# A change to a kernel

A Trainium2 kernel in raw Bass. Each change is traced through the code before it is run; then its result is given, and at the end why.

## The inputs

From the reference program:

~~~python
D_MODEL = 1024
BATCH = 1
SEQ = 128
DEPTH = 1
DEC_BATCH = 1
DEC_SEQ = 512
PAST_LEN = 128
GRID_W = 64
D_MIX = D_MODEL
GLA_HEADS = 4
GLA_WIDTH = D_MIX // 2
GLA_DV = GLA_WIDTH // GLA_HEADS
GLA_DK = GLA_DV // 2
GLA_LOWRANK = 16
GLA_GATE_NORM = 16.0
GLA_CHUNK = 64
SGU_WIDTH = D_MIX - GLA_WIDTH
SGU_GROUPS = 4
SGU_CH = SGU_WIDTH // SGU_GROUPS
SGU_CHUNK = 128
N_EXPERTS = 16
EC_CAPACITY_FACTOR = 2
D_EXPERT = 2048
EPS = 1e-6
QK_W = GLA_HEADS * GLA_DK
OFF_Q = 0
OFF_K = OFF_Q + QK_W
OFF_V = OFF_K + QK_W
OFF_G = OFF_V + GLA_WIDTH
OFF_AF = OFF_G + GLA_WIDTH
OFF_AB = OFF_AF + GLA_LOWRANK
OFF_U = OFF_AB + GLA_LOWRANK
OFF_SV = OFF_U + SGU_WIDTH
D_IN = OFF_SV + SGU_WIDTH
kernel_name = "hybrid_gla_sgu_ecmoe_diffusion_step"
_drawn_inputs = setup_inputs
def setup_inputs(seed: int = 0) -> dict:
    key = jax.random.key(seed)
    ks = jax.random.split(key, 32)
    f32 = jnp.float32
    nrm = lambda i, shape, s: jax.random.normal(ks[i], shape, f32) * s
    st_shape = (DEC_BATCH, DEPTH, GLA_HEADS, GLA_DK, GLA_DV)
    return {
        "x_prompt": nrm(0, (BATCH, SEQ, D_MODEL), 1.0),
        "x_sample": nrm(1, (DEC_BATCH, DEC_SEQ, D_MODEL), 1.0),
        "state_gla_fwd": nrm(2, st_shape, 0.5),
        "state_gla_bwd": nrm(3, st_shape, 0.5),
        "c": nrm(4, (DEC_BATCH, D_MODEL), 1.0),
        "c_ctx": nrm(5, (D_MODEL,), 1.0),
        "ada_w": nrm(6, (DEPTH, D_MODEL, 6 * D_MODEL), 0.5 * D_MODEL ** -0.5),
        "ada_b": nrm(7, (DEPTH, 6 * D_MODEL), 0.02),
        "norm1_w": 1.0 + nrm(8, (DEPTH, D_MODEL), 0.02),
        "w_in": nrm(9, (DEPTH, D_MODEL, D_IN), D_MODEL ** -0.5),
        "gla_wa2_f": nrm(10, (DEPTH, GLA_LOWRANK, QK_W), GLA_LOWRANK ** -0.5),
        "gla_ba_f": nrm(11, (DEPTH, QK_W), 0.1),
        "gla_wa2_b": nrm(12, (DEPTH, GLA_LOWRANK, QK_W), GLA_LOWRANK ** -0.5),
        "gla_ba_b": nrm(13, (DEPTH, QK_W), 0.1),
        "gla_norm_w": 1.0 + nrm(14, (DEPTH, GLA_DV), 0.02),
        "sgu_norm_w": 1.0 + nrm(15, (DEPTH, SGU_WIDTH), 0.02),
        "sgu_ws": nrm(16, (DEPTH, SGU_GROUPS, SGU_CHUNK, SGU_CHUNK), SGU_CHUNK ** -0.5),
        "sgu_bs": 1.0 + nrm(17, (DEPTH, SGU_GROUPS, SGU_CHUNK), 0.02),
        "w_out": nrm(18, (DEPTH, D_MIX, D_MODEL), D_MIX ** -0.5),
        "norm2_w": 1.0 + nrm(19, (DEPTH, D_MODEL), 0.02),
        "router_w": nrm(20, (DEPTH, D_MODEL, N_EXPERTS), D_MODEL ** -0.5),
        "exp_w1": nrm(21, (DEPTH, N_EXPERTS, D_MODEL, D_EXPERT), D_MODEL ** -0.5),
        "exp_w3": nrm(22, (DEPTH, N_EXPERTS, D_MODEL, D_EXPERT), D_MODEL ** -0.5),
        "exp_w2": nrm(23, (DEPTH, N_EXPERTS, D_EXPERT, D_MODEL), D_EXPERT ** -0.5),
        "final_norm_w": 1.0 + nrm(24, (D_MODEL,), 0.02),
    }
def setup_inputs(seed=0):
    import zlib
    import numpy as np
    out = dict(_drawn_inputs(seed))
    spreads = {}
    factors = {'state_gla_fwd': 8.0,
     'state_gla_bwd': 8.0,
     'gla_norm_w': 8.0,
     'sgu_norm_w': 8.0,
     'sgu_bs': 8.0,
     'norm2_w': 8.0,
     'final_norm_w': 2.873}
    for name, (base, spread) in spreads.items():
        noise = np.random.default_rng([zlib.crc32(name.encode()), seed]).standard_normal(out[name].shape)
        drawn = base * np.exp(spread * noise) if base else spread * noise
        out[name] = __import__('jax').numpy.asarray(drawn.astype(out[name].dtype))
    for name, factor in factors.items():
        out[name] = (out[name] * factor).astype(out[name].dtype)
    return out
~~~

## The kernel

This version passes the check below. Parts that the changes do not touch are left out, as marked.

~~~python
from contextlib import ExitStack
import numpy as np
import concourse.bass as bass
from concourse import mybir
ALU = mybir.AluOpType
ACT = mybir.ActivationFunctionType
F32 = mybir.dt.float32
I32 = mybir.dt.int32
U32 = mybir.dt.uint32
AX_X = mybir.AxisListType.X
P = 128
D = 1024
KT = D // P
SAMPLE, PROMPT = 512, 128
TILES = (SAMPLE + PROMPT) // P
ST = SAMPLE // P
TOK = SAMPLE + PROMPT
HEADS, DK, DV = 4, 64, 128
CH = 64
CHUNKS = TOK // CH
SCH = SAMPLE // CH
LOWRANK = 16
GATE_NORM = 16.0
GROUPS = 4
EXPERTS = 16
FE = 2048
CAP_S, CAP_P = 2 * SAMPLE // EXPERTS, 2 * PROMPT // EXPERTS
SLOTS = CAP_S + CAP_P
# ... lines 29 to 31 left out
COL_QK, COL_V, COL_G, COL_A, COL_U, COL_SV = 0, 512, 1024, 1536, 1568, 2080
BANKS = 8
ADA_ORDER = list(range(12))
PAIRS = KT // 2
CHUNK_F = 4096
# ... lines 37 to 43 stand in the diff
    return 4 * (kt // 2) + kt % 2
def shape_constants():
    j = np.arange(P)[:, None]
    i = np.arange(P)[None, :]
    same = (j // CH) == (i // CH)
    ident = np.eye(P, dtype=np.float32)
    fwd = (same & (j <= i)).astype(np.float32)
    bwd = (same & (j > i)).astype(np.float32)
    keep = np.broadcast_to((np.arange(TOK) % CH != 0).astype(np.float32), (P, TOK))
    table = np.concatenate([ident, fwd, bwd, keep], axis=1).astype(np.float32)
# ... lines 54 to 58 left out
    token = np.arange(SAMPLE)[None, :]
    row_of = (token // GRID_W == np.arange(SAMPLE // GRID_W)[:, None]).astype(np.float32)
    col_of = (token[:, 0:P] % GRID_W == np.arange(GRID_W)[:, None]).astype(np.float32)
    return table, np.concatenate([emb(SAMPLE // GRID_W), row_of], axis=1), np.concatenate([emb(GRID_W), col_of], axis=1)
FRONT = {("cvec",): 1, ("posC",): 4, ("posR", 0): 5, ("posR", 1): 6, ("posR", 2): 7, ("posR", 3): 0, ("vec",): 1, ("adaF", 0): 1, ("adaG", 0): 6,
         ("xT", 0): 2, ("adaF", 1): 7, ("xT", 1): 3, ("adaG", 1): 6, ("xT", 2): 4, ("xT", 3): 5, ("qkS", 0): 1, ("qkS", 1): 2, ("qkS", 2): 0,
# ... lines 65 to 71 stand in the diff
    names = list(FRONT)
    names += [("qkP",), ("wsT",)]
    names += [("aS",), ("aP",)] + [("zS", h) for h in range(HEADS)] + [("zP",)]
# ... lines 75 to 84 stand in the diff
        if t == 2:
            names += [("mix", ST)]
        names += [("o", t - 1)] + ([("logit", t - 4)] if t >= 4 else []) + [("out", t - 2, 0)]
# ... lines 88 to 101 stand in the diff
    for name in names:
        bank = FRONT.get(name, PLACED.get(name))
        if bank is None:
# ... lines 105 to 108 left out
JOB, TRUNK_IN_BANK = job_numbers()
# ... lines 110 to 115 left out
PART = 32
PADDED = 3 * PART
# ... lines 118 to 121 left out
TRUNK_CHUNKS = [(ADA[0], 0), (ADA[1], 1), (("in", COL_QK), 2), (ADA[2], "first"), (ADA[3], "second"), (ADA[4], 0), (("in", COL_V), 1),
                (ADA[5], 2), (("in", COL_G), 0), (ADA[6], 1), (ADA[7], 2), (ADA[8], 1), (("in", COL_U), 0), (("in", COL_SV), 2), (ADA[9], 1),
                (("out", 0), 0), (("out", 512), 1), (ADA[10], 2), (ADA[11], 2)]
CHUNK_OF = {c: n for n, (c, slot) in enumerate(TRUNK_CHUNKS)}
# ... lines 126 to 129 left out
    before = [i for i in range(n) if CHUNK_SLOT[i] == slot]
# ... lines 131 to 134 left out
def trunk_kernel(nc, x_prompt, x_sample, s0_f, s0_b, c, c_ctx, ada_w, ada_b, norm1_w, w_in, wa2_f, ba_f,
                 wa2_b, ba_b, gla_norm_w, sgu_norm_w, sgu_ws, sgu_bs, w_out, norm2_w, router_w, w1, w3, w2,
                 final_norm_w, table, pos_row, pos_col, y_prompt, y_sample, new_f, new_b):
    with ExitStack() as ctx:
# ... lines 139 to 144 left out
        ident = consts[:, 0:P]
# ... lines 146 to 149 left out
        vecs = sb("vecs", 96)
        vecs2 = sb("vecs2", 3 * KT)[:].rearrange("p (i k) -> p i k", i=3)
        bias_two = sb("bias_two", EXPERTS)[0:2]
# ... lines 153 to 165 left out
        hT = feat[:].rearrange("p (k n) -> p k n", k=KT)
# ... lines 167 to 171 left out
        chunk_decay = sb("chunk_decay", HEADS * CHUNKS)[:].rearrange("p (h n) -> p h n", h=HEADS)
        up = TRUNK_RING * CHUNK_F
        q = ring[:, up:up + 2560].rearrange("p (h n) -> p h n", h=HEADS)
        k = ring[:, up + 2560:up + 5120].rearrange("p (h n) -> p h n", h=HEADS)
        v = ring[:, up + 5120:up + 7680].rearrange("p (t n) -> p t n", t=TILES)
        g = ring[:, up + 7680:up + 10240].rearrange("p (t n) -> p t n", t=TILES)
        att = ring[:, up + 10240:up + 11264].rearrange("p (b h n) -> p b h n", b=2, h=HEADS)
# ... lines 179 to 181 left out
        pos_r = ring[0:SAMPLE // GRID_W, up:up + 1024]
        pos_c = ring[0:GRID_W, up + 1024:up + 1024 + 512 + P]
        both = sb("both", 15872)
# ... lines 185 to 187 left out
        states = both[:, 0:5120].rearrange("p (n h e) -> p n h e", n=CHUNKS, h=HEADS)
        xn = both[:, 0:5120].rearrange("p (t d) -> p t d", t=TILES)
        gate1_rows = both[:, 5120:7168].rearrange("p (w d) -> p w d", w=2)
        kd = both[:, 7680:10240].rearrange("p (t h d) -> p t h d", t=TILES, h=HEADS)
        a_up = both[:, 7680:8192].rearrange("p (h n) -> p h n", h=HEADS)
# ... lines 193 to 195 left out
        ws = both[:, 9216:9728].rearrange("p (g n) -> p g n", g=GROUPS)
        o_tok = both[:, 7680:8704].rearrange("p (b n) -> p b n", b=2)
        o_sq = both[:, 8704:9216]
        o_first = both[:, 7168:7680]
        out_tmp = both[:, 9216:10240].rearrange("p (b n) -> p b n", b=2)
# ... lines 201 to 223 stand in the diff
        xe_rows = both[0:SLOTS, 1536:2560]
        h_rows = both[:, 3584:5120].rearrange("p (r n) -> p r n", r=3)
        h = both[:, 5120:6656].rearrange("p (f n) -> p f n", f=FE // P)
        silu_h = both[:, 6656:7680].rearrange("p (b n) -> p b n", b=2)
        slot_tok = both[:, 7680:7696].bitcast(U32)
        slot_prob = both[:, 7712:7744].rearrange("p (i e) -> p i e", i=2)
        prob_now = both[:, 7744:7746]
        slot_out_p = both[:, 7746:7762].bitcast(U32)
        slot_first_s = both[:, 7762:7778].bitcast(U32)
        slot_first_p = both[:, 7778:7794].bitcast(U32)
        slot_quarter = both[:, 7794:7842].bitcast(U32).rearrange("p (r e) -> p r e", r=PARTS)
# ... lines 235 to 244 left out
        last_y_p = both[0:PART, 13824:14848]
        slot_half = both[:, 7842:7858].bitcast(U32)
        y_out = feat[:].rearrange("p (t d) -> p t d", t=TILES)
        y_pair = both[0:2 * PART, 14848:15872].rearrange("p (i n) -> p i n", i=2)
        def o_rows(t):
            return o_first if t == 0 else o_tok[:, t % 2, :]
# ... lines 251 to 254 left out
        def s_vn(t):
            return both[:, 7680 + 512 * t:8192 + 512 * t]
# ... lines 257 to 323 left out
        sguw_loaded = sem("sguw_loaded")
# ... lines 325 to 358 left out
        s_ready = sem("s_ready")
# ... lines 360 to 378 left out
        state_saved = sem("state_saved")
        def bank(n):
            return psum[:, n % BANKS, :]
        def wait_filled(eng, n):
            eng.wait_ge(psum_filled[n % BANKS], n // BANKS + 1)
        def wait_stored(eng, n):
            eng.wait_ge(psum_stored[n % BANKS], n // BANKS + 1)
        def wait_bank_free(pe, n):
            if n >= BANKS:
                wait_stored(pe, n - BANKS)
        def filled(ins, n):
            ins.then_inc(psum_filled[n % BANKS], 1)
        def stored(ins, n):
            ins.then_inc(psum_stored[n % BANKS], 1)
# ... lines 393 to 406 left out
        def wait_trunk_chunk(pe, n):
            slot = CHUNK_SLOT[n]
            if slot in EXTRA:
                pe.wait_ge(extra_loaded[slot], 16)
                return extra[slot].rearrange("p (k n) -> p k n", k=KT)
            pe.wait_ge(slot_loaded[slot], 16 * loads_up_to(n))
            return chunk(slot).rearrange("p (k n) -> p k n", k=KT)
# ... lines 414 to 417 left out
        def wait_trunk_chunk_read(sp, n):
            name, col = TRUNK_CHUNKS[n][0]
            if name == "ada" and col == 0:
                wait_filled(sp, JOB["adaF", 1])
            elif name == "ada" and col // 512 in SUMMED:
                sp.wait_ge(ada_step, 2 * KT * (col // 512 - 3))
            elif name == "ada":
# ... lines 425 to 431 stand in the diff
        def wait_expert_chunk_read(sp, m, expert):
            back, m = (1, m + EXPERT_LOADS) if m < 0 else (0, m)
# ... lines 434 to 444 left out
        ada_k = ada_w[0].rearrange("(k p) n -> p k n", p=P)
        in_k = w_in[0].rearrange("(k p) n -> p k n", p=P)
# ... lines 447 to 453 stand in the diff
        def _(sp):
            sp.dma_start(pos_c, pos_col).then_inc(pos_loaded, 16)
# ... lines 456 to 458 left out
            qk_slot = chunk(CHUNK_SLOT[CHUNK_OF["in", COL_QK]]).rearrange("p (k n) -> p k n", k=KT)
# ... lines 460 to 473 left out
            def load_expert_chunk(m, expert):
                slot = EXPERT_SLOT[m % RING]
                if m < 8:
                    which, k2 = EXPERT_CHUNKS[m]
                    src = (w1, w3)[which][0, bass.ds(expert, 1)].rearrange("a (p k) n -> p (a k) n", p=P)[:, 2 * k2:2 * k2 + 2, :]
                    dst = chunk(slot).rearrange("p (k n) -> p k n", k=2)
                else:
                    src = w2[0, bass.ds(expert, 1)].rearrange("a (p k) n -> p (a k) n", p=P)[:, (m - 8) * 4:(m - 8) * 4 + 4, :]
                    dst = chunk(slot).rearrange("p (k n) -> p k n", k=4)
                sp.dma_start(dst, src).then_inc(slot_loaded[slot], 16)
            for n, ((name, col), slot) in enumerate(TRUNK_CHUNKS):
# ... lines 485 to 493 left out
                src = {"ada": ada_k, "in": in_k, "out": out_k}[name][:, :, col:col + 512]
                sp.dma_start(chunk(slot).rearrange("p (k n) -> p k n", k=KT), src).then_inc(slot_loaded[slot], 16)
                if n == 5:
                    sp.dma_start(consts[:, P:], table[:, P:3 * P + TOK]).then_inc(consts_loaded, 16)
# ... lines 498 to 504 left out
                if n == 14:
                    sp.wait_ge(fin_ready, 1)
                    sp.dma_start(new_f[0, 0].rearrange("h d e -> d h e"), fin[0:DK, :, :]).then_inc(state_saved, 16)
                    sp.dma_start(new_b[0, 0].rearrange("h d e -> d h e"), fin[DK:P, :, :]).then_inc(state_saved, 16)
# ... lines 509 to 533 left out
            sp.wait_ge(state_saved, 32)
            sp.wait_ge(last_saved, 32)
        @block.gpsimd
        def _(pool):
# ... lines 538 to 542 left out
            for gr in range(4):
                lo = gr * PART
                pool.dma_start(a_up[lo:lo + LOWRANK, :, 0:DK], wa2_f[0].rearrange("r (h n) -> r h n", n=DK)).then_inc(wa_loaded, 16)
                pool.dma_start(a_up[lo + LOWRANK:lo + 2 * LOWRANK, :, DK:P], wa2_b[0].rearrange("r (h n) -> r h n", n=DK))\
                    .then_inc(wa_loaded, 16)
            pool.dma_start(w_a, in_k[:, :, COL_A:COL_A + 2 * LOWRANK]).then_inc(wa_loaded, 16)
# ... lines 549 to 555 stand in the diff
                pool.dma_start(gate1_sums[0:1, w, :], ada_b[:, 128 * GATE1:128 * GATE1 + D]).then_inc(gate1_bias_loaded, 16)
            wait_filled(pool, JOB["adaR", 3])
            nc.gpsimd.memset(att, 0.0).then_inc(pool_zeroed, 1)
            pool.wait_ge(ident_loaded, 16)
            nc.gpsimd.tensor_scalar(twice_diag, ident, 1.0, None, ALU.add).then_inc(twice_diag_ready, 1)
            pool.wait_ge(twice_diag_ready, 1)
            def double_diagonal(t):
                wait_stored(pool, JOB["attF", t])
                wait_stored(pool, JOB["attB", t])
                nc.gpsimd.tensor_tensor(att[:, t % 2, :, :], att[:, t % 2, :, :], twice_diag[:, None, :].to_broadcast([P, HEADS, P]), ALU.mult)\
# ... lines 566 to 584 left out
            cols = [slice(half * 512, (half + 1) * 512) for half in range(2)]
            def prompt_gate(half):
                wait_stored(pool, JOB["out", ST, half])
                nc.gpsimd.tensor_tensor(out_tmp[:, half, :], out_tmp[:, half, :], gate1_rows[:, 1, cols[half]], ALU.mult).then_inc(residual_step, 1)
            prompt_gate(0)
            pool.wait_ge(residual_step, 1)
            nc.gpsimd.tensor_tensor(x[:, ST, cols[0]], x[:, ST, cols[0]], out_tmp[:, 0, :], ALU.add).then_inc(residual_step, 1)
            pool.wait_ge(xn2_saved, 16 * ST)
            wait_stored(pool, JOB["slotsS",])
            pool.indirect_dma_start(out=xe_rows[0:CAP_S, :], out_offset=None, in_=xn2_dram[0:SAMPLE, :],
                                    in_offset=bass.IndirectOffsetOnAxis(ap=slot_first_s[0:CAP_S, 0:1], axis=0)).then_inc(gathered, 16)
            prompt_gate(1)
            pool.wait_ge(residual_step, 3)
            nc.gpsimd.tensor_tensor(x[:, ST, cols[1]], x[:, ST, cols[1]], out_tmp[:, 1, :], ALU.add).then_inc(x1_ready, 1)
            save_rows(ST)
            pool.dma_start(final_w, final_norm_w.rearrange("(a n) -> a n", a=1).to_broadcast([P, D])).then_inc(final_loaded, 16)
# ... lines 601 to 637 left out
        def _(pe):
            def ada_product(c5, steps=range(2)):
                if c5 < PAIRS:
                    pe.wait_ge(ada_shift_loaded[c5], 16)
                w = wait_trunk_chunk(pe, CHUNK_OF["ada", 512 * c5])
# ... lines 643 to 651 left out
            def ada_first_product(half):
                pe.wait_ge(ada_first_loaded, 32)
                if half == 1:
                    pe.wait_ge(ada_second_loaded, 16)
                    wait_trunk_chunk(pe, CHUNK_OF["ada", 0])
# ... lines 657 to 673 left out
            def ada_turn(c5):
                wait_stored(pe, JOB["adaR", c5])
# ... lines 676 to 689 left out
            def project(name, col, tiles=range(TILES)):
                w = wait_trunk_chunk(pe, CHUNK_OF["in", col])
                for t in tiles:
                    n = JOB[name, t]
                    wait_bank_free(pe, n)
                    for kt in range(KT):
                        mm = nc.tensor.matmul(bank(n), hT[:, kt, t * P:(t + 1) * P], w[:, kt, :],
                                              start=(kt == 0), stop=(kt == KT - 1))
                    filled(mm, n)
# ... lines 699 to 762 left out
            wait_trunk_chunk(pe, CHUNK_OF["in", COL_QK])
# ... lines 764 to 818 left out
            for t in range(TILES):
# ... lines 820 to 824 left out
                for hd in range(HEADS):
                    for half, n in enumerate(jobs):
# ... lines 827 to 829 left out
                        if hd == HEADS - 1:
                            filled(mm, n)
            def gate2_product(half):
                pe.wait_ge(gate_pick_ready, 1)
                wait_stored(pe, JOB["adaR", 10 + half])
# ... lines 835 to 838 left out
                nc.tensor.matmul(bank(n)[0:CAP_S, :], gate_pick[:, 0:1].to_broadcast([P, CAP_S]), rows, start=True, stop=True)
                filled(nc.tensor.matmul(bank(n)[CAP_S:PADDED, :], gate_pick[:, 1:2].to_broadcast([P, PART]), rows, start=True, stop=True), n)
            def attention(t):
# ... lines 842 to 844 left out
                for hd in range(HEADS):
                    for d, n in enumerate(jobs):
                        mm = nc.tensor.matmul(bank(n)[:, hd * P:(hd + 1) * P], k[d * DK:(d + 1) * DK, hd, t * P:(t + 1) * P],
                                              q[d * DK:(d + 1) * DK, hd, t * P:(t + 1) * P], start=True, stop=True)
                        if hd == HEADS - 1:
                            filled(mm, n)
            def gla_out(t):
# ... lines 852 to 854 left out
                for hd in range(HEADS):
# ... lines 856 to 858 left out
                for hd in range(HEADS):
# ... lines 860 to 864 left out
                filled(mm, n)
            def mix_channels(t):
                n = JOB["mix", t]
# ... lines 868 to 875 stand in the diff
                for w in range(2):
                    for half in range(2):
                        n = JOB["g1", 2 * w + half]
# ... lines 879 to 888 stand in the diff
            attention(1)
            wait_stored(pe, JOB["wsT",])
            project("sv", COL_SV, [0])
            sum_rows(9)
            project("sv", COL_SV, [1])
# ... lines 894 to 896 left out
            for t in range(2, TILES):
                project("sv", COL_SV, [t])
                mix_channels(t - 1)
            def spare_products(name, at, count):
                wait_bank_free(pe, JOB[(name,) + at])
                for i in range(count):
# ... lines 903 to 924 stand in the diff
            def by_row(rows):
                return rows.rearrange("p (m k) -> p k m", k=KT)
            def route_turn(t):
                pe.wait_ge(x1_ready, t + 1)
                for half in range(2):
                    n = JOB["hT", t, half]
                    wait_bank_free(pe, n)
                    for j in range(4):
                        kt = 4 * half + j
                        mm = nc.tensor.transpose(bank(n)[:, j * P:(j + 1) * P], by_row(x[:, t, :])[:, kt, :], ident)
                    filled(mm, n)
            def route_parts(t):
                n = JOB["lgT", t]
                wait_bank_free(pe, n)
                wait_stored(pe, JOB["hT", t, 0])
                wait_stored(pe, JOB["hT", t, 1])
                for i in range(2):
                    for gr in range(4):
                        kt = 4 * i + gr
                        mm = nc.tensor.matmul(bank(n)[gr * PART:(gr + 1) * PART, 0:P], router_amp[:, kt].rearrange("p w e -> p (w e)"), h2T[:, kt, :],
                                              start=(i == 0), stop=(i == 1))
                filled(mm, n)
            def route_sum(t):
                w = 0 if t < ST else 1
                n = JOB["logit", t]
                wait_bank_free(pe, n)
                wait_stored(pe, JOB["lgT", t])
                filled(nc.tensor.matmul(bank(n)[:, 0:EXPERTS], logit_parts, group_sum[:, w * EXPERTS:(w + 1) * EXPERTS], start=True, stop=True), n)
            def route_bias_sums():
                n = JOB["bias_two",]
# ... lines 955 to 957 left out
                filled(mm, n)
            def route_bias():
                wait_stored(pe, JOB["bias_two",])
# ... lines 961 to 1047 left out
            def expert_products(expert, first=False, last=False):
# ... lines 1049 to 1082 left out
                if first:
                    behind = {(0, 0, 0): [lambda: route_parts(ST)], (0, 0, 1): [lambda: route_sum(ST)], (0, 1, 0): [lambda: gate2_product(0), prompt_probs],
# ... lines 1085 to 1144 left out
        def _(act):
# ... lines 1146 to 1150 left out
            act.dma_start(ident, table[:, 0:P]).then_inc(ident_loaded, 16)
            for row, src in vec_sources:
                act.dma_start(vec_rows[row:row + src.shape[0], 0:src.shape[1]], src).then_inc(c_loaded if row < C_ROWS else vecs_loaded, 16)
            act.dma_start(vec_rows[V_BA:V_BA + HEADS, DK:P], ba_b.rearrange("a (h n) -> (a h) n", n=DK)).then_inc(vecs_loaded, 16)
# ... lines 1155 to 1212 left out
            for m in range(5):
                n = JOB["qkS", m] if m < 4 else JOB["qkP",]
                wait_filled(act, n)
                for mm in ([m] if m < 4 else range(4)):
                    dst, scale = (q, DK ** -0.5) if mm < 2 else (k, 1.0)
                    for hh in range(2):
                        for half in range(2):
                            src = bank(n)[hh * DK:(hh + 1) * DK, :] if m < 4 else bank(n)[hh * DK:(hh + 1) * DK, mm * P:(mm + 1) * P]
# ... lines 1221 to 1231 left out
            def store_v(t):
                n = JOB["v", t]
                wait_filled(act, n)
                stored(nc.scalar.copy(v[:, t, :], bank(n)), n)
# ... lines 1236 to 1243 left out
            nc.scalar.activation(chunk_decay, stats[:, 40:80].rearrange("p (h n) -> p h n", h=HEADS), ACT.Exp,
# ... lines 1245 to 1249 left out
            for t in range(TILES):
                n = JOB["kd", t]
                wait_filled(act, n)
                stored(nc.scalar.copy(kd[:, t, :, :], bank(n).rearrange("p (h n) -> p h n", h=HEADS)), n)
            act.wait_ge(qe_ready, 1)
            act.wait_ge(ke_ready, 1)
            for ck in range(CHUNKS):
                n = JOB["ds", ck]
                wait_filled(act, n)
                src = bank(n).rearrange("p (h e) -> p h e", h=HEADS)
# ... lines 1260 to 1264 left out
                else:
                    dsts = [(slice(0, DK), fin[0:DK, :, :]), (slice(DK, P), states[DK:P, SCH, :, :])]
# ... lines 1267 to 1294 stand in the diff
            def scale_rows(t):
                act.wait_ge(x1_recip, t + 1)
                nc.scalar.activation(x1_scale[:, t:t + 1], stats[:, 97:98], ACT.Sqrt).then_inc(x1_rs, 1)
                act.wait_ge(x1_rs, t + 1)
                nc.scalar.activation(xn2[:, t, :], x[:, t, :], ACT.Copy, scale=x1_scale[:, t:t + 1]).then_inc(xn2_ready, 1)
            def o_store(t):
# ... lines 1301 to 1307 stand in the diff
            def h2_store(t):
                n = JOB["hT", t, 0]
                wait_filled(act, n)
                if t > 0:
                    wait_filled(act, JOB["lgT", t - 1])
                stored(nc.scalar.copy(h2T[:, 0:4, :], bank(n).rearrange("p (k n) -> p k n", k=4)), n)
            for t in range(TILES):
                n = JOB["sv", t]
                wait_filled(act, n)
                stored(nc.scalar.activation(s_vn(t), bank(n), ACT.Gelu_apprx_tanh), n)
# ... lines 1318 to 1338 left out
            def gate2_rows(half):
                store_ada_rows(10 + half, 11 + half)
                wait_stored(act, JOB["adaR", 10 + half])
# ... lines 1342 to 1397 left out
        def _(dve):
# ... lines 1399 to 1428 left out
            def sum_ada(c5):
# ... lines 1430 to 1437 left out
                if c5 in (8, 9):
                    wait_filled(dve, JOB["sum", 6 if c5 == 8 else 8])
# ... lines 1440 to 1575 left out
            def advance(rows, dst, src, ck):
                for hd in range(HEADS):
                    ins = nc.vector.scalar_tensor_tensor(dst[rows, hd, :], src[rows, hd, :], chunk_decay[rows, hd, ck:ck + 1],
# ... lines 1579 to 1586 left out
            def mask(t):
                for name, m in (("attF", mask_f), ("attB", mask_b)):
# ... lines 1589 to 1594 left out
                    stored(nc.vector.copy_predicated(att[:, t % 2, :, :], m[:, None, :].to_broadcast([P, HEADS, P]),
                                                     bank(n).rearrange("p (h n) -> p h n", h=HEADS)), n)
            def head_norm(t):
                ot, squares = o_rows(t), keep[:, 0:512] if t == 0 else o_sq
                wait_stored(dve, JOB["o", t])
                link(nc.vector.tensor_tensor(squares, ot, ot, ALU.mult))
                link(nc.vector.tensor_reduce(stats[:, 104:108], squares.rearrange("p (g n) -> p g n", g=HEADS), AX_X, ALU.add))
                mean_recip(stats[:, 104:108], stats[:, 104:108], DV, o_recip)
                dve.wait_ge(o_rs, t + 1)
                o3 = ot.rearrange("p (g n) -> p g n", g=HEADS)
                link(nc.vector.tensor_tensor(o3, o3, stats[:, 108:112, None].to_broadcast([P, HEADS, P]), ALU.mult))
# ... lines 1606 to 1608 left out
            mask(0)
            mask(1)
# ... lines 1611 to 1623 stand in the diff
                                                    vecs2[:, 0, :, None].to_broadcast([P, KT, 2]), ALU.add, ALU.mult))
                dve.wait_ge(router_loaded, 16)
                for w in range(2):
                    ins = nc.vector.tensor_tensor(router_amp[:, :, w, :], router, amp2[:, :, w:w + 1].to_broadcast([P, KT, EXPERTS]), ALU.mult)
                ins.then_inc(router_amp_ready, 1)
            dve.wait_ge(sguw_loaded, 16)
            for t in range(TILES):
                wait_stored(dve, JOB["sv", t])
                sv = s_vn(t)
                link(nc.vector.tensor_tensor(sgu_sq, sv, sv, ALU.mult))
                link(nc.vector.tensor_reduce(stats[:, 80:84], sgu_sq.rearrange("p (g n) -> p g n", g=GROUPS), AX_X, ALU.add))
                mean_recip(stats[:, 80:84], stats[:, 80:84], P, sgu_recip)
                dve.wait_ge(sgu_rs, t + 1)
                sv3 = sv.rearrange("p (g n) -> p g n", g=GROUPS)
                nc.vector.tensor_tensor(sv3, sv3, stats[:, 84:88, None].to_broadcast([P, GROUPS, P]), ALU.mult)\
# ... lines 1639 to 1641 left out
                if t == 1:
# ... lines 1643 to 1646 left out
                    nc.vector.tensor_reduce(group_sum, ident.rearrange("p (g c) -> p c g", g=4), AX_X, ALU.add).then_inc(group_sum_ready, 1)
                    dve.wait_ge(group_sum_ready, 1)
                    nc.vector.tensor_tensor(gate_pick, group_sum[:, 0:2], ident[:, 2:3].to_broadcast([P, 2]), ALU.add).then_inc(gate_pick_ready, 1)
                    nc.vector.tensor_tensor(fold.rearrange("p (a n) -> p a n", a=2), ident[:, None, 0:CAP_S].to_broadcast([P, 2, CAP_S]),
                                            ident[:, None, CAP_S:P].to_broadcast([P, 2, CAP_S]), ALU.add).then_inc(fold_ready, 1)
            def residual(t, half):
                w = 0 if t < ST else 1
                n = JOB["out", t, half]
                cols = slice(half * 512, (half + 1) * 512)
                wait_filled(dve, n)
                stored(nc.vector.tensor_tensor(out_tmp[:, half, :], bank(n), gate1_rows[:, w, cols], ALU.mult), n)
                wait_stored(dve, n)
                ins = nc.vector.tensor_tensor(x[:, t, cols], x[:, t, cols], out_tmp[:, half, :], ALU.add)
# ... lines 1660 to 1665 left out
            def store_route(t):
                n = JOB["hT", t, 1]
                wait_filled(dve, n)
                if t > 0:
                    wait_filled(dve, JOB["lgT", t - 1])
                stored(nc.vector.tensor_copy(h2T[:, 4:8, :], bank(n).rearrange("p (k n) -> p k n", k=4)), n)
            def store_logit_parts(t):
                n = JOB["lgT", t]
                wait_filled(dve, n)
                if t > 0:
                    wait_filled(dve, JOB["logit", t - 1])
                stored(nc.vector.tensor_copy(logit_parts, bank(n)[:, 0:P]), n)
            def store_logits(t):
                n = JOB["logit", t]
# ... lines 1680 to 1683 left out
            n = JOB["bias_two",]
            wait_filled(dve, n)
            stored(nc.vector.tensor_copy(bias_two, bank(n)[0:2, 0:EXPERTS]), n)
            for t in range(2, TILES + 1):
# ... lines 1688 to 1692 left out
                if t == 2:
                    mix_store(ST)
                    for qd in range(4):
                        wait_stored(dve, JOB["g1", qd])
                    n = JOB["bias",]
                    wait_filled(dve, n)
# ... lines 1699 to 1705 stand in the diff
                    link(ins)
                residual(t - 2, 0)
                if t >= 3:
# ... lines 1709 to 1714 left out
            def softmax(lo, hi):
# ... lines 1716 to 1719 left out
                nc.vector.tensor_tensor(part, part, top[:, :, None].to_broadcast([P, n, EXPERTS]), ALU.subtract).then_inc(max_ready, 1)
# ... lines 1721 to 1724 left out
                nc.vector.tensor_tensor(probs[:, lo:hi, 0:EXPERTS], part, total[:, :, None].to_broadcast([P, n, EXPERTS]), ALU.mult)\
                    .then_inc(probs_ready, 1)
            def top_round(work, r, name=None, last=False):
# ... lines 1728 to 1732 left out
                link(nc.vector.max(top_val[rows, eight], values))
                ins = nc.vector.max_index(top_at[rows, eight], top_val[rows, eight], values)
# ... lines 1735 to 1737 left out
                ins = nc.vector.match_replace(out=work, in_to_replace=top_val[rows, eight], in_values=values, imm_value=-1.0)
# ... lines 1739 to 1750 left out
            wait_stored(dve, JOB["logit", ST - 1])
# ... lines 1752 to 1759 left out
            nc.vector.copy_predicated(top_rows[:, 0, 0:CAP_S], half_mask.bitcast(I32), first_at).then_inc(top_rows_ready, 1)
# ... lines 1761 to 1764 left out
            nc.vector.tensor_tensor(top_rows[:, 1, 0:CAP_S], own_val, half_val, ALU.max).then_inc(slots_ready, 1)
            nc.vector.tensor_tensor(top_rows[:, 1, CAP_S:P], own_val, half_val, ALU.max)
            xe_parts = ((slice(0, CAP_S), 0), (slice(CAP_S, SLOTS), 1))
            def modulate(src, half, own, parts=xe_parts):
                kt = slice(4 * half, 4 * half + 4)
                first, end = parts[0][0].start, parts[-1][0].stop
                src = src[:, 0:4 * (end - first)].rearrange("p (k n) -> p k n", k=4)
# ... lines 1772 to 1790 left out
            wait_stored(dve, JOB["logit", ST])
# ... lines 1792 to 1816 left out
            nc.vector.tensor_copy(top_rows[:, 2, PADDED:PADDED + CAP_P], top_val[0:EXPERTS, CAP_S:SLOTS]).then_inc(top_rows_ready, 1)
# ... lines 1818 to 1828 left out
            src = bank(n)[:, 0:KT * CAP_P].rearrange("p (k n) -> p k n", k=KT)
# ... lines 1830 to 1866 left out
            def expert_work(expert, last=False):
# ... lines 1868 to 1909 left out
                for half in range(2):
                    rows, cols = slice(PART * half, PART * (half + 1)), slice(512 * half, 512 * (half + 1))
# ... lines 1912 to 1919 left out
                for half in range(2):
                    rows, cols = slice(CAP_S * half, CAP_S * (half + 1)), slice(512 * half, 512 * (half + 1))
# ... lines 1922 to 1950 left out
~~~

## The check

Each version is built for the chip and then run in the instruction-level simulator with its race detector on. The run must end, and the outputs must be finite and agree with the reference within bounds. A version can fail by a data race, a semaphore race, a deadlock, NaN or inf, wrong values, a read of memory that it has not written, or a refusal by the build. The simulator fills memory that was never written with NaN and refuses most reads of bytes that still belong to an earlier tile.

## Change 1, to the kernel above

~~~diff
--- before.py
+++ after.py
@@ -37,7 +37,7 @@
 RING = 6
 TRUNK_RING = 3
 ZERO_PRODUCTS = 2
-V_C, V_CCTX, V_ADAB, V_N1, V_BS, V_BA, V_GLAW, V_ROWS = 0, 8, 16, 64, 72, 76, 80, 81
+V_C, V_CCTX, V_ADAB, V_N1, V_SGUW, V_BA, V_GLAW, V_ROWS = 0, 8, 16, 64, 72, 76, 80, 81
 C_ROWS = V_ADAB
 GATE1, SHIFT2, SCALE2, GATE2 = 16, 24, 32, 40
 def shift1(kt):
@@ -65,7 +65,7 @@
          ("qkS", 3): 3, ("adaR", 1): 6, ("adaT", 1): 7, ("xT", 4): 4, ("xT", 5): 5, ("adaR", 2): 6, ("adaT", 2): 7, ("xTp", 0): 6,
          ("xTp", 1): 7, ("xT", 6): 4, ("xT", 7): 5, ("adaR", 3): 6, ("adaT", 3): 7}
 SUMMED = range(4, 10)
-PLACED = {("adaR", 10): 6, ("mT", ST, 0): 7, ("mT", ST, 1): 3, ("pS",): 2, ("out", ST, 0): 0, ("out", ST, 1): 1, ("adaR", 11): 3,
+PLACED = {("adaR", 10): 6, ("mT", ST): 7, ("pS",): 2, ("out", ST, 0): 0, ("out", ST, 1): 1, ("adaR", 11): 3,
           ("slotsS",): 7, ("g2", 0): 7, ("hT", ST, 0): 5, ("hT", ST, 1): 4, ("lgT", ST): 7, ("XS", 0): 2, ("XS", 1): 6, ("logit", ST): 5,
           ("pP",): 5, ("slots",): 5, ("g2", 1): 7, ("XP",): 6}
 def job_numbers():
@@ -75,10 +75,10 @@
     names += [("v", t) for t in range(TILES)]
     names += [("g", t) for t in range(TILES)] + [("sum", 6)]
     names += [("kd", 0), ("kd", 1), ("sum", 7)] + [("kd", t) for t in range(2, TILES)] + [("ds", n) for n in range(CHUNKS)]
-    names += [("u", 0), ("sum", 8)] + [("g1", qd) for qd in range(4)] + [("u", t) for t in range(1, TILES)]
+    names += [("uS", 0), ("sum", 8)] + [("g1", qd) for qd in range(4)] + [("uS", gr) for gr in range(1, GROUPS)] + [("uP",)]
     names += [(name, t) for t in range(2) for name in ("attF", "attB")]
     names += [("sv", 0), ("sum", 9), ("sv", 1), ("mix", 0), ("o", 0)] + [(name, t - i) for t in range(2, TILES) for i, name in enumerate(("sv", "mix"))]
-    names += [("bias_two",), ("mT", 0, 0), ("mT", 0, 1)]
+    names += [("bias_two",), ("mT", 0)]
     for t in range(2, TILES + 1):
         if t < TILES:
             names += [("attF", t), ("attB", t)]
@@ -88,14 +88,14 @@
         if t == 2:
             names += [("bias",)]
         if t < TILES:
-            names += [("mT", t - 1, 0), ("mT", t - 1, 1)]
+            names += [("mT", t - 1)]
         if t >= 3:
             names += [("hT", t - 3, 0), ("hT", t - 3, 1)]
         names += [("out", t - 2, 1)]
         if t >= 3:
             names += [("lgT", t - 3)]
     names += [("adaR", 10), ("hT", ST - 1, 0), ("hT", ST - 1, 1), ("logit", ST - 2), ("lgT", ST - 1), ("logit", ST - 1)]
-    names += [("mT", ST, 0), ("mT", ST, 1), ("pS",), ("out", ST, 0), ("slotsS",), ("out", ST, 1), ("adaR", 11)]
+    names += [("mT", ST), ("pS",), ("out", ST, 0), ("slotsS",), ("out", ST, 1), ("adaR", 11)]
     names += [("XS", 0), ("XS", 1), ("hT", ST, 0), ("hT", ST, 1), ("lgT", ST), ("logit", ST), ("g2", 0)]
     names += [("pP",), ("slots",), ("g2", 1), ("XP",)]
     numbers, in_bank, turn = {}, [0] * BANKS, 4
@@ -201,23 +201,23 @@
         s = both[:, 10240:12800].rearrange("p (t n) -> p t n", t=TILES)
         gate1_sums = both[:, 10752:12800].rearrange("p (w d) -> p w d", w=2)
         ada_sums = both[:, 12800:14848].rearrange("p (b w n) -> p b w n", b=2, w=2)
-        mixT = both[:, 12800:14848].rearrange("p (b k n) -> p b k n", b=2, k=KT)
+        mixT = both[:, 12800:13824].rearrange("p (b k n) -> p b k n", b=2, k=HEADS)
         sgu_sq = both[:, 13824:14336]
         fin = both[:, 14336:14848].rearrange("p (h e) -> p h e", h=HEADS)
         ada_rows = both[:, 12800:13824].rearrange("p (b n) -> p b n", b=2)
         h2T = both[:, 14848:15872].rearrange("p (k n) -> p k n", k=KT)
         zeros = both[:, 14848:15360]
         wsT = both[:, 14848:15360].rearrange("p (g n) -> p g n", g=GROUPS)
-        sgu_w = both[:, 15360:15872]
+        sgu_b = both[:, 15360:15872]
         half_rows = slice(PART, PART + EXPERTS)
-        top_work = both[0:PART + EXPERTS, 10240:10496]
-        top_work_p = both[0:EXPERTS, 10496:10624]
-        top_at = both[0:PART + EXPERTS, 10880:10976].bitcast(U32)
-        top_val = both[0:PART + EXPERTS, 10976:11072]
-        half_val, half_at, first_at, half_mask = (both[0:EXPERTS, 10624 + CAP_S * i:10624 + CAP_S * (i + 1)] for i in range(4))
-        top_rows = both[0:EXPERTS, 11072:12224].rearrange("p (i n) -> p i n", i=9)
-        quarter_at = both[0:EXPERTS, 12224:12228].rearrange("p (a n) -> p a n", a=4)
-        assert 12228 <= 10240 + 512 * ST
+        top_rows = both[0:EXPERTS, 10240:11392].rearrange("p (i n) -> p i n", i=9)
+        quarter_at = both[0:EXPERTS, 11392:11396].rearrange("p (a n) -> p a n", a=4)
+        top_at = both[0:PART + EXPERTS, 11400:11496].bitcast(U32)
+        top_val = both[0:PART + EXPERTS, 11496:11592]
+        half_val, half_at, first_at, half_mask = (both[0:EXPERTS, 11592 + CAP_S * i:11592 + CAP_S * (i + 1)] for i in range(4))
+        top_work = both[0:PART + EXPERTS, 11848:12104]
+        top_work_p = both[0:EXPERTS, 12104:12232]
+        assert 11592 <= 10240 + 512 * (ST - 1) and 12232 <= 10240 + 512 * ST
         xe = both[:, 0:768].rearrange("p (k n) -> p k n", k=KT)
         xq = both[:, 768:1536].rearrange("p (r n) -> p r n", r=PARTS)
         xe_rows_p = both[0:CAP_P, 2560:3584]
@@ -425,7 +425,7 @@
                 wait_filled(sp, JOB["adaR", col // 512])
             elif name == "in":
                 last = {COL_QK: ("qkP",), COL_V: ("v", TILES - 1), COL_G: ("g", TILES - 1),
-                        COL_U: ("u", TILES - 1), COL_SV: ("sv", TILES - 1)}[col]
+                        COL_U: ("uP",), COL_SV: ("sv", TILES - 1)}[col]
                 wait_filled(sp, JOB[last])
             else:
                 wait_filled(sp, JOB["out", TILES - 1, col // 512])
@@ -447,7 +447,7 @@
         out_k = w_out[0].rearrange("(k p) n -> p k n", p=P)
         vec_sources = [(V_C, c.rearrange("a (k n) -> (a k) n", n=P)), (V_CCTX, c_ctx.rearrange("(k n) -> k n", n=P)),
                        (V_ADAB, ada_b.rearrange("a (k n) -> (a k) n", n=P)), (V_N1, norm1_w.rearrange("a (k n) -> (a k) n", n=P)),
-                       (V_BS, sgu_bs[0]), (V_GLAW, gla_norm_w),
+                       (V_SGUW, sgu_norm_w.rearrange("a (g n) -> (a g) n", n=P)), (V_GLAW, gla_norm_w),
                        (V_BA, ba_f.rearrange("a (h n) -> (a h) n", n=DK))]
         block = ctx.enter_context(nc.Block())
         @block.sync
@@ -549,7 +549,7 @@
             pool.dma_start(router, router_w[0].rearrange("(p k) e -> p k e", k=KT)).then_inc(router_loaded, 16)
             for i, src in enumerate((norm2_w[0], ada_b[0, 128 * SHIFT2:128 * SHIFT2 + D], ada_b[0, 128 * SCALE2:128 * SCALE2 + D])):
                 pool.dma_start(vecs2[:, i, :], src.rearrange("(p k) -> p k", k=KT)).then_inc(vecs2_loaded, 16)
-            pool.dma_start(sgu_w, sgu_norm_w.to_broadcast([P, 512])).then_inc(sguw_loaded, 16)
+            pool.dma_start(sgu_b, sgu_bs.rearrange("a g n -> a (g n)").to_broadcast([P, 512])).then_inc(sguw_loaded, 16)
             nc.gpsimd.memset(gate1_sums, 0.0).then_inc(gate1_zeroed, 1)
             pool.wait_ge(gate1_zeroed, 1)
             for w in range(2):
@@ -868,8 +868,8 @@
                 pe.wait_ge(sgu_vn_ready, t + 1)
                 wait_bank_free(pe, n)
                 for gr in range(GROUPS):
-                    mm = nc.tensor.matmul(bank(n)[:, gr * P:(gr + 1) * P], wsT[:, gr, :],
-                                          s_vn(t)[:, gr * P:(gr + 1) * P], start=True, stop=True)
+                    mm = nc.tensor.matmul(bank(n)[:, gr * P:(gr + 1) * P], s_vn(t)[:, gr * P:(gr + 1) * P],
+                                          wsT[:, gr, :], start=True, stop=True)
                 filled(mm, n)
             def gate1_products():
                 pe.wait_ge(ada_step, 4 * KT)
@@ -879,10 +879,28 @@
                         wait_bank_free(pe, n)
                         filled(nc.tensor.matmul(bank(n), ones.to_broadcast([P, P]), gate1_sums[:, w, half * 512:(half + 1) * 512],
                                                 start=True, stop=True), n)
-            project("u", COL_U, [0])
+            def gate_channels(gr):
+                w = wait_trunk_chunk(pe, CHUNK_OF["in", COL_U])
+                n = JOB["uS", gr]
+                wait_bank_free(pe, n)
+                for kt in range(KT):
+                    mm = nc.tensor.matmul(bank(n), w[:, kt, gr * P:(gr + 1) * P], hT[:, kt, 0:SAMPLE], start=(kt == 0), stop=(kt == KT - 1))
+                filled(mm, n)
+            def gate_channels_prompt():
+                w = wait_trunk_chunk(pe, CHUNK_OF["in", COL_U])
+                n = JOB["uP",]
+                wait_bank_free(pe, n)
+                for gr in range(GROUPS):
+                    for kt in range(KT):
+                        mm = nc.tensor.matmul(bank(n)[:, gr * P:(gr + 1) * P], w[:, kt, gr * P:(gr + 1) * P], hT[:, kt, SAMPLE:TOK],
+                                              start=(kt == 0), stop=(kt == KT - 1))
+                filled(mm, n)
+            gate_channels(0)
             sum_rows(8)
             gate1_products()
-            project("u", COL_U, range(1, TILES))
+            for gr in range(1, GROUPS):
+                gate_channels(gr)
+            gate_channels_prompt()
             pe.wait_ge(qe_ready, 1)
             pe.wait_ge(ke_ready, 1)
             attention(0)
@@ -903,22 +921,20 @@
                     nc.tensor.matmul(bank(JOB[(name,) + at])[:, 0:3 * P], ident, consts[:, 0:3 * P], start=True, stop=True)
             def mix_turn(t):
                 pe.wait_ge(o_ready, t + 1)
+                n = JOB["mT", t]
+                wait_bank_free(pe, n)
+                for j in range(HEADS):
+                    mm = nc.tensor.transpose(bank(n)[:, j * P:(j + 1) * P], o_rows(t)[:, j * P:(j + 1) * P], ident)
+                filled(mm, n)
+            def mix_out(t, half, behind=None):
+                wait_stored(pe, JOB["mT", t])
                 pe.wait_ge(s_ready, t + 1)
-                for half in range(2):
-                    n = JOB["mT", t, half]
-                    wait_bank_free(pe, n)
-                    src = o_rows(t) if half == 0 else s[:, t, :]
-                    for j in range(4):
-                        mm = nc.tensor.transpose(bank(n)[:, j * P:(j + 1) * P], src[:, j * P:(j + 1) * P], ident)
-                    filled(mm, n)
-            def mix_out(t, half, behind=None):
-                wait_stored(pe, JOB["mT", t, 0])
-                wait_stored(pe, JOB["mT", t, 1])
                 w = wait_trunk_chunk(pe, CHUNK_OF["out", 512 * half])
                 n = JOB["out", t, half]
                 wait_bank_free(pe, n)
                 for kt in range(KT):
-                    mm = nc.tensor.matmul(bank(n), mixT[:, t % 2, kt, :], w[:, kt, :], start=(kt == 0), stop=(kt == KT - 1))
+                    mix = mixT[:, t % 2, kt, :] if kt < HEADS else s[:, t, (kt - HEADS) * P:(kt - HEADS + 1) * P]
+                    mm = nc.tensor.matmul(bank(n), mix, w[:, kt, :], start=(kt == 0), stop=(kt == KT - 1))
                     if behind is not None and kt == behind[0]:
                         behind[1]()
                 filled(mm, n)
@@ -1267,28 +1283,27 @@
                 for rows, dst in dsts:
                     ins = nc.scalar.copy(dst, src[rows])
                 stored(ins, n)
-            for t in range(TILES):
-                n = JOB["u", t]
+            wait_filled(act, JOB["g1", 3])
+            for gr in range(GROUPS):
+                n = JOB["uS", gr]
                 wait_filled(act, n)
-                stored(nc.scalar.activation(s[:, t, :], bank(n), ACT.Gelu_apprx_tanh), n)
-                if t == 0:
+                stored(nc.scalar.activation(s[:, 0:ST, gr * P:(gr + 1) * P], bank(n).rearrange("p (t n) -> p t n", t=ST),
+                                            ACT.Gelu_apprx_tanh), n)
+                if gr == 0:
                     for qd in range(4):
                         n = JOB["g1", qd]
                         wait_filled(act, n)
                         stored(nc.scalar.copy(gate1_rows[:, qd // 2, (qd % 2) * 512:(qd % 2) * 512 + 512], bank(n)), n)
+            n = JOB["uP",]
+            wait_filled(act, n)
+            stored(nc.scalar.activation(s[:, ST, :], bank(n), ACT.Gelu_apprx_tanh), n)
             def mix_store(t):
-                n = JOB["mT", t, 0]
+                n = JOB["mT", t]
                 wait_filled(act, n)
-                if t == 1:
-                    act.wait_ge(state_saved, 32)
-                    act.wait_ge(s_ready, TILES)
                 if t >= 2:
                     wait_filled(act, JOB["out", t - 2, 1])
-                stored(nc.scalar.activation(mixT[:, t % 2, 0:4, :], bank(n).rearrange("p (k n) -> p k n", k=4), ACT.Identity,
+                stored(nc.scalar.activation(mixT[:, t % 2, :, :], bank(n).rearrange("p (k n) -> p k n", k=4), ACT.Identity,
                                             bias=0.0, scale=vecs[:, V_GLAW:V_GLAW + 1]), n)
-                n = JOB["mT", t, 1]
-                wait_filled(act, n)
-                stored(nc.scalar.copy(mixT[:, t % 2, 4:8, :], bank(n).rearrange("p (k n) -> p k n", k=4)), n)
             def square(t):
                 act.wait_ge(x1_ready, t + 1)
                 nc.scalar.activation(xn2[:, t, :], x[:, t, :], ACT.Square, accum_out=stats[:, 96:97]).then_inc(x1_squared, 1)
@@ -1301,7 +1316,7 @@
                 n = JOB["o", t]
                 wait_filled(act, n)
                 if t >= 3:
-                    wait_filled(act, JOB["mT", t - 2, 0])
+                    wait_filled(act, JOB["mT", t - 2])
                 stored(nc.scalar.copy(o_rows(t), bank(n)), n)
                 act.wait_ge(o_recip, t + 1)
                 nc.scalar.activation(stats[:, 108:112], stats[:, 104:108], ACT.Sqrt).then_inc(o_rs, 1)
@@ -1611,13 +1626,13 @@
             def mix_store(t):
                 n = JOB["mix", t]
                 wait_filled(dve, n)
-                stored(nc.vector.tensor_tensor(sgu_sq, bank(n), sgu_w, ALU.mult), n)
-                wait_stored(dve, n)
                 for gr in range(GROUPS):
                     cols = slice(gr * P, (gr + 1) * P)
-                    ins = nc.vector.scalar_tensor_tensor(s[:, t, cols], sgu_sq[:, cols], vecs[:, V_BS + gr:V_BS + gr + 1],
-                                                         s[:, t, cols], ALU.add, ALU.mult)
-                ins.then_inc(s_ready, 1)
+                    ins = nc.vector.scalar_tensor_tensor(sgu_sq[:, cols], bank(n)[:, cols], vecs[:, V_SGUW + gr:V_SGUW + gr + 1],
+                                                         sgu_b[:, cols], ALU.mult, ALU.add)
+                stored(ins, n)
+                wait_stored(dve, n)
+                nc.vector.tensor_tensor(s[:, t, :], s[:, t, :], sgu_sq, ALU.mult).then_inc(s_ready, 1)
                 dve.wait_ge(s_ready, t + 1)
             def second_amps():
                 link(nc.vector.scalar_tensor_tensor(amp2, mod[:, SCALE2:SCALE2 + KT, :], 1.0,
@@ -1699,7 +1714,7 @@
                     stored(nc.vector.tensor_copy(bias_rows, bank(n)[:, 0:2 * EXPERTS].rearrange("p (w e) -> p w e", w=2)), n)
                     wait_stored(dve, n)
                 if t == TILES:
-                    wait_filled(dve, JOB["mT", ST - 1, 1])
+                    wait_filled(dve, JOB["out", ST - 2, 1])
                     nc.vector.memset(top_rows, 0.0)
                     for a in range(4):
                         ins = nc.vector.memset(quarter_at[:, a, :], float(a))
~~~

### Trace

1. Hunks in order.
 - Constants: `V_BS` rows 72..75 become `V_SGUW`.
 - `PLACED`: `("mT", ST, 0)` in bank 7 and `("mT", ST, 1)` in bank 3 become `("mT", ST)` in bank 7.
 - Job names: `u` becomes `uS` ×4 plus `uP`, and each pair of `mT` jobs becomes one.
 - SBUF: `mixT` halves to 12800:13824, `sgu_w` becomes `sgu_b`, and the `top_*` areas move.
 - SP: the last reader of `COL_U` is `uP`. `vec_sources` and the Pool load swap the norm weight and the bias.
 - PE: `mix_channels` swaps operands. `gate_channels` and `gate_channels_prompt` are added. `mix_turn` makes one job. `mix_out` reads `s` directly.
 - ACT: new gelu stores with a wait on `("g1", 3)`. `mix_store` loses `state_saved`, `s_ready` and the second copy. `o_store` waits on `("mT", t - 2)`.
 - DVE: `mix_store` is rewritten. The wait before the `top_rows` memset becomes `("out", ST - 2, 1)`.

2. Is the arithmetic the same? `gate_channels(gr)` gives bank[channel, token] = sum over features of w·hT, 512 columns of fp32, one bank. ACT stores it to `s[:, 0:ST, gr*P:(gr+1)*P]`, so s[c, t, gr·128+i] is channel gr·128+c of token i in tile t. `uP` gives the same layout for tile 4. The new mix is sum_j vn[j,c]·wsT[j,i], the transpose of the old one. The norm weight is now per partition (`vecs[:, V_SGUW + gr]`), and the bias runs along the free axis, equal on all partitions. `mix_out` takes 4 transposed tiles from `mixT` and 4 from `s`, each [channel, token], as lhsT. Values agree.

3. Are the operands legal? The DVE `scalar_tensor_tensor` has one PSUM tensor, one SBUF tensor and a [P,1] scalar. Its four writes to `sgu_sq` precede `stored`, which is waited on before the multiply; `s_ready` is waited on afterwards. `sgu_b` is loaded under `sguw_loaded`, which DVE waits for before the sv loop. The four rows of `sgu_norm_w` load under `vecs_loaded` as the four rows of `sgu_bs` did. Closed.

4. Does the wider first gelu store hit `gate1_sums`? `s` is 10240:12800 and `gate1_sums` is 10752:12800. The first store touches tiles 1..3, and `wait_filled(act, JOB["g1", 3])` precedes it. PE fills `g1` from that buffer in order, so its reads are done. Can that wait block PE? `uS 0`, `sum 8` and `g1` 0..3 are six consecutive rotated jobs in six banks, so no `g1` needs the bank of `uS 0`. Closed.

5. Overlaps of `mixT`. Buffer 0 is 12800:13312 and buffer 1 is 13312:13824, so `sgu_sq` (13824) and `fin` (14336) are no longer overwritten. That explains the dropped waits at t == 1. `last_y_p` at 13824:14848 later covers `fin`; whether its writer waits on `state_saved` is in lines left out. Possible race, not decidable.

6. Does `top_rows` clobber live `s`? It is 10240:11392 and `quarter_at` ends at 11396, in tiles 0..2 (tile 2 is 11264:11776). The memset waits for `("out", 2, 1)`, PE's last read of tile 2. `top_work` at 11848 is in tile 3, whose last reader `("out", 3, 1)` is before `pS` and `("logit", 3)` on PE. Closed.

7. Bank rotation, since four rotated jobs vanish (one each for `mT` 0..3). `turn` starts at 4. Assuming only unplaced names take a turn: qkP 4, wsT 5, aS 6, aP 7, zS 0..3, zP 4, v 5,6,7,0,1, g 2..6, sum6 7, kd0 0, kd1 1, sum7 2, kd2..4 3,4,5, ds 6,7,0,...,7, uS0 0, sum8 1, g1 2..5, uS1..3 6,7,0, uP 1. Then att 2..5, sv0 6, sum9 7, sv1 0, mix0 1, o0 2, the sv/mix pairs 3,4,5,6,7,0, bias_two 1, mT0 2.

8. The main loop.
 - t=2: attF 3, attB 4, mix4 5, o1 6, out00 7, bias 0, mT1 1, out01 2.
 - t=3: attF 3, attB 4, o2 5, out10 6, mT2 7, hT0 0 and 1, out11 2, lgT0 3.
 - t=4: attF 4, attB 5, o3 6, logit0 7, out20 0, mT3 1, hT1 2 and 3, out21 4, lgT1 5.
 - t=5: o4 6, logit1 7, out30 0, hT2 1 and 2, out31 3, lgT2 4.

 Every reuse here is eight jobs back, to an earlier tile step. No cycle shows.

9. The tail: `("adaR", 10)` is placed in bank 6. Then hT(3,0) takes 5, hT(3,1) takes 6, logit2 7, lgT3 0, logit3 1. So hT(3,1) follows adaR 10 in bank 6, and `wait_bank_free` makes PE wait until adaR 10 is stored. Before the change the tail was shifted by four: hT(3,0) 1, hT(3,1) 2, logit2 3, lgT3 4, logit3 5. Nothing followed adaR 10 in bank 6 until `("XS", 1)`. That agrees with a table made to let adaR 10 sit for long.

10. When is adaR 10 stored? `gate2_rows(half)` on ACT calls `store_ada_rows(10 + half, ...)`, and `gate2_product(0)` reads the rows inside the first expert. The printed buffer for such rows is `ada_rows`, 12800:13824. In the passing code `mix_store(4)` writes exactly 12800:13824 (buffer 0, all eight kt) after `("mT", 4, ...)`, and out(4,0) and out(4,1) read it. Rows put there before that store would be lost before `gate2_product(0)`. So the passing code must store adaR 10 after out(4,1) is filled, if it uses `ada_rows`. The body of `store_ada_rows` and the call place are left out.

11. Follow PE under that order. The order of the job names is adaR 10, hT(3,0), hT(3,1), logit2, lgT3, logit3, mT4, pS, out(4,0), slotsS, out(4,1). At hT(3,1) PE waits for `psum_stored[6]` to count adaR 10. ACT reaches that store only behind `mix_store(4)`, which needs mT4 filled, which PE issues after hT(3,1). Each waits for the other for ever. The changed code adds no earlier store of adaR 10.

12. Other placed jobs: mT4 in 7 follows logit2, pS in 2 follows hT(2,1), out(4,0) in 0 follows lgT3, out(4,1) in 1 follows logit3, adaR 11 in 3 follows out(3,1). All are stored by work that does not need the later job. Only bank 6 closes a cycle.

13. Weighing: the layout, arithmetic and SBUF reuse hold. The unseen `state_saved` order is only possible as a race and lies later. The bank 6 collision comes from names the change shortened without re-placing adaR 10, and the old overlap of `ada_rows` with `mixT` points to a late store. The forecast is a deadlock between PE at hT(3,1) and ACT, with the hidden place of the store as the remaining doubt.

Verdict before the run: it deadlocks (chance of passing: 30 in 100).

### Result

The version deadlocked.

~~~text
DeadlockException: Deadlock detected!
simulate(): machine quiescent with 18 timeline(s) still parked — deadlock:
  Core 0: PE waits for ACT, ACT waits for DVE, DVE waits for PE.
  The program has branches, so an instruction said to be still to come may never run.
  Core 0: PE is stuck at I-1576 (Matmult, kernel.py:950): psum_stored6 (Sem114) is 19 and must be >= 20. ACT I-3002 (Ten
~~~

## Trying a fix

Steps 9 to 11 found it: `psum_stored6` at 19 of 20 is `("adaR", 10)` unstored, and PE's kernel.py:950 is the transpose of `("hT", 3, 1)`. ACT's cut line leaves its wait unseen. The patch restores the five tail banks and guards step 5's `fin`.

~~~diff
--- before.py
+++ after.py
@@ -68,5 +68,6 @@
 PLACED = {("adaR", 10): 6, ("mT", ST): 7, ("pS",): 2, ("out", ST, 0): 0, ("out", ST, 1): 1, ("adaR", 11): 3,
           ("slotsS",): 7, ("g2", 0): 7, ("hT", ST, 0): 5, ("hT", ST, 1): 4, ("lgT", ST): 7, ("XS", 0): 2, ("XS", 1): 6, ("logit", ST): 5,
-          ("pP",): 5, ("slots",): 5, ("g2", 1): 7, ("XP",): 6}
+          ("pP",): 5, ("slots",): 5, ("g2", 1): 7, ("XP",): 6,
+          ("hT", ST - 1, 0): 1, ("hT", ST - 1, 1): 2, ("logit", ST - 2): 3, ("lgT", ST - 1): 4, ("logit", ST - 1): 5}
 def job_numbers():
     names = list(FRONT)
@@ -1716,4 +1717,5 @@
                 if t == TILES:
                     wait_filled(dve, JOB["out", ST - 2, 1])
+                    dve.wait_ge(state_saved, 32)
                     nc.vector.memset(top_rows, 0.0)
                     for a in range(4):
~~~

Bank 6 again has no job between `("adaR", 10)` and `("XS", 1)`, as in the passing kernel. The five pinned jobs follow hT(2,0), hT(2,1), out(3,1), lgT(2) and lgT(1), all stored without later PE work. The wait for `state_saved` comes later than the one the passing kernel had on ACT, so it should end. The remaining risks are a hidden race in the moved `top_*` areas and a left-out use of the shorter `mixT`. Chance of passing: 80 in 100.

The patched version passed the check.

The run confirms that the five placements end the deadlock; the patched version was not run on a chip. They cure the fault and keep the whole merge of the `mT` jobs. The hunk `dve.wait_ge(state_saved, 32)` is a guess at the left-out writer of `last_y_p`. Its need is not proven, and it orders DVE's later work behind the state's DMAs.

## Why change 1 failed

The rule comes from the kernel's code: `wait_bank_free` makes a job wait for the store of the job before it in its bank. PE issues its jobs in order, so the store of a placed job must not need the next job in its bank, nor any work that PE issues after that job.

In the passing kernel the rotation gave `("hT", ST - 1, 1)` bank 2, so the next job in bank 6 after `("adaR", 10)` was `("XS", 1)`. Nothing but the length of the rotation protected this.

A chip would hang too: the Trainium skill's page on debugging hangs lists unsatisfiable semaphore waits as a cause (not run).

The trace in hindsight. Steps 9 to 11 decided it. A recount agrees: bank 6 holds 7 `FRONT` jobs, then aS, v1, g4, ds0, ds8, uS1, sv0, mix2, o1, out(1,0), o3 and o4, 19 in all, before `("adaR", 10)`.

Step 11 is false in the route: "Each waits for the other for ever", with ACT held by mT4. The message gives three parties, with DVE between ACT and PE. DVE is likely in `store_route(ST - 1)`, at `wait_filled(dve, n)` for the transpose that PE cannot issue; what ACT waits for is in left-out lines.

Step 8 is false in one clause: "Every reuse here is eight jobs back, to an earlier tile step". By its own list, lgT0 in bank 3 follows attF of the same step t=3, and out21 and lgT1 in banks 4 and 5 follow attF and attB of the same step t=4. The deadlock does not come from these reuses.

Steps 10 and 11 placed adaR 10's store by inference from `ada_rows`. The result confirms that the store is late, not the reason given.

The two runs shown do not settle step 5's possible `state_saved` race: the first run ended in the deadlock, and the patched version adds a wait there.

To carry over. When a change removes jobs from a rotating PSUM bank assignment that also has fixed placements, recount the banks up to the end, and check for each job with a new predecessor in its bank that the predecessor's store does not need that job or any work that PE issues after it.
